# A change to a kernel

A Trainium2 kernel in raw Bass. Each change is traced through the code before it is run; then its result is given, and at the end why.

## The inputs

From the reference program:

~~~python
D_MODEL = 1024
BATCH = 1
SEQ = 256
DEPTH = 2
GRID_W = 64
CTX_LEN = 256
RET_HEADS = 4
RET_QK_HEAD = 128
RET_V_HEAD = 256
RET_QK_WIDTH = RET_HEADS * RET_QK_HEAD
RET_V_WIDTH = RET_HEADS * RET_V_HEAD
CONV_WIDTH = 1024
CONV_TAPS = 3
D_FF = 2816
CHUNK = 128
N_MOD = 9
ROPE_BASE = 10000.0
NORM_EPS = 1e-6
IN_SECTIONS = (RET_QK_WIDTH, RET_V_WIDTH, RET_QK_WIDTH, RET_V_WIDTH, CONV_WIDTH, CONV_WIDTH, CONV_WIDTH, D_MODEL, D_MODEL)
IN_WIDTH = 2 * RET_QK_WIDTH + 2 * RET_V_WIDTH + 3 * CONV_WIDTH + 2 * D_MODEL
KV_WIDTH = RET_QK_WIDTH + RET_V_WIDTH
kernel_name = "hybrid_retention_shortconv_macaron_dit"
_drawn_inputs = setup_inputs
def setup_inputs(seed: int = 0) -> dict:
    key = jax.random.key(seed)
    ks = jax.random.split(key, 20)
    def nrm(k, shape, scale=1.0):
        return jax.random.normal(k, shape, jnp.float32) * scale
    base_decay = jnp.log1p(-jnp.power(2.0, -5.0 - jnp.arange(RET_HEADS, dtype=jnp.float32)))
    return {
        "x": nrm(ks[0], (BATCH, SEQ, D_MODEL)),
        "c": nrm(ks[1], (BATCH, D_MODEL)),
        "ctx": nrm(ks[2], (BATCH, CTX_LEN, D_MODEL)),
        "c_ctx": nrm(ks[3], (D_MODEL,)),
        "norm_w": 1.0 + nrm(ks[4], (DEPTH, 3, D_MODEL), 0.05),
        "w_mod": nrm(ks[5], (DEPTH, D_MODEL, N_MOD * D_MODEL), 0.3 * D_MODEL ** -0.5),
        "b_mod": nrm(ks[6], (DEPTH, N_MOD * D_MODEL), 0.02),
        "ffn1_w_up": nrm(ks[7], (DEPTH, D_MODEL, 2 * D_FF), D_MODEL ** -0.5),
        "ffn1_w_down": nrm(ks[8], (DEPTH, D_FF, D_MODEL), D_FF ** -0.5),
        "w_in": nrm(ks[9], (DEPTH, D_MODEL, IN_WIDTH), D_MODEL ** -0.5),
        "ret_log_decay": base_decay[None, None, :] * (1.0 + nrm(ks[10], (DEPTH, 2, RET_HEADS), 0.05)),
        "conv_w": nrm(ks[11], (DEPTH, CONV_TAPS, CONV_WIDTH), CONV_TAPS ** -0.5),
        "w_ret_out": nrm(ks[12], (DEPTH, RET_V_WIDTH, D_MODEL), RET_V_WIDTH ** -0.5),
        "w_conv_out": nrm(ks[13], (DEPTH, CONV_WIDTH, D_MODEL), CONV_WIDTH ** -0.5),
        "w_out": nrm(ks[14], (DEPTH, D_MODEL, D_MODEL), D_MODEL ** -0.5),
        "ffn2_w_up": nrm(ks[15], (DEPTH, D_MODEL, 2 * D_FF), D_MODEL ** -0.5),
        "ffn2_w_down": nrm(ks[16], (DEPTH, D_FF, D_MODEL), D_FF ** -0.5),
        "final_norm_w": 1.0 + nrm(ks[17], (D_MODEL,), 0.05),
    }
def setup_inputs(seed=0):
    import zlib
    import numpy as np
    out = dict(_drawn_inputs(seed))
    spreads = {}
    factors = {'c_ctx': 3.007, 'norm_w': 2.982}
    for name, (base, spread) in spreads.items():
        noise = np.random.default_rng([zlib.crc32(name.encode()), seed]).standard_normal(out[name].shape)
        drawn = base * np.exp(spread * noise) if base else spread * noise
        out[name] = __import__('jax').numpy.asarray(drawn.astype(out[name].dtype))
    for name, factor in factors.items():
        out[name] = (out[name] * factor).astype(out[name].dtype)
    return out
~~~

## The kernel

This version passes the check below. Parts that the changes do not touch are left out, as marked.

~~~python
import math
from contextlib import ExitStack
import numpy as np
import concourse.bass as bass
from concourse import mybir
F32 = mybir.dt.float32
F32R = mybir.dt.float32r
ACT = mybir.ActivationFunctionType
ALU = mybir.AluOpType
AXX = mybir.AxisListType.X
P = 128
D = 1024
KT = D // P
NX = 256
NC = 256
DEPTH = 2
HEADS, DK, DV = 4, 128, 256
FF = 2816
JF = FF // P
EPS = 1e-6
# ... lines 21 to 26 stand in the diff
COL_K, COL_V, COL_Q, COL_G, COL_CB, COL_CC, COL_CX, COL_GR, COL_GC = (
    0, 512, 1536, 2048, 3072, 4096, 5120, 6144, 7168)
VT_BMOD = (0, 128)
VT_NORM, VT_FINAL, VT_CONV = 72, 120, 200
CK_ID, CK_COMB, CK_W = 0, 128, 132
CM_COS, CM_SIN, CM_REL, CM_RELP, CM_RELN, CM_CF, CM_CB = (
# ... lines 33 to 58 left out
HALF = 256
GROUP = 256
V_SPARE = (2, 4)
# ... lines 62 to 64 left out
        self.bank, self.use = bank, use
# ... lines 66 to 76 left out
        self.stages = []
# ... lines 78 to 81 left out
        self.slot, self.prior, self.landed, self.pair = {}, {}, {}, {}
# ... lines 83 to 101 left out
def plan():
# ... lines 103 to 161 left out
        after = p.stages[at + 1] if at + 1 < len(p.stages) else None
# ... lines 163 to 258 left out
    for i, pair in enumerate(PAIRS):
        for e, u in enumerate(pair):
            p.slot[u], p.prior[u], p.pair[u] = u, None, (i, e)
        user[2 * i] = user[2 * i + 1] = pair[1]
    for s in p.stages:
        rows = s.layer == DEPTH - 1 and s.T == NX
        for c in range(s.n):
# ... lines 266 to 268 left out
            slot = (u + (rows and s.kind in ("up", "down"))) % SLOTS
            if s.kind in ("v", "g"):
                slot = (V_SPARE[s.layer] + 2 + c % 4) % SLOTS
            if rows and s.kind == "out" and c >= 3:
                slot = SLOTS + c - 4 if c > 3 else SLOTS + 4
            elif rows and s.kind == "up" and c in (6, 7):
                slot = SLOTS + c - 6
            elif rows and s.kind == "down" and JF - 8 <= c < JF - 4:
                slot = SLOTS + c - (JF - 8)
            p.slot[u], p.prior[u] = slot, user.get(slot)
            user[slot] = u
            uses[slot] = p.landed[u] = uses.get(slot, 0) + (32 if s.kind == "up" and slot >= SLOTS else 16)
    return p
def build(nc, x, c, ctx_in, c_ctx, norm_w, w_mod, b_mod, up1, down1, w_in, log_decay, conv_w,
          w_ret, w_conv, w_out, up2, down2, final_w, keep_in, mix_in, out):
    pl = plan()
    stages = pl.stages
    es = ExitStack()
    cursor = [1152]
    def place(name, shape, dt=F32, at=None):
        size = 4 * int(np.prod(shape[1:]))
        if at is None:
            at = cursor[0]
            cursor[0] += (size + 31) // 32 * 32
        return nc.alloc_sbuf_tensor_at(name, shape, dt, offset=at)
    H = place("H", [P, KT, 512])
    XN = place("XN", [P, KT, 2, 512], F32, cursor[0])
    Y = place("Y", [P, KT, 2, 512], F32R)
    zone = cursor[0]
    cursor[0] += 98304
    Z = place("Z", [P, JF, 2, 512], F32R, zone)
    R = place("R", [P, KT, 2, 512], F32R, zone)
    CM = place("CM", [P, CM_W], F32, zone)
    G4 = place("G4", [P, 4, 512], F32, zone + 4 * CM_W)
    PXR, PXL = [place(n, [P, 2, 4, 256], dt, zone + 8192) for n, dt in (("PXR", F32), ("PXL", F32R))]
    PCR, PCL = [place(n, [P, 2, 2, 256], dt, zone + 16384) for n, dt in (("PCR", F32), ("PCL", F32R))]
# ... lines 305 to 315 left out
    M = place("M", [P, KT, 2, 512], F32R, zone + 65536)
    PARTS = place("PARTS", [P, 2, 2, 512], F32, zone + 90112)
    MODRAW = [place(f"MODRAW{s}", [P, UW], F32, zone + 90112 + 4096 * s) for s in range(2)]
# ... lines 319 to 327 left out
    VR, VL = [[[place(f"{n}{l}{i}", [P, 2, 4, DV], dt, cursor[0] + 4 * UW * (SLOTS * i + V_SPARE[l])) for i in range(2)]
               for l in range(DEPTH)] for n, dt in (("VR", F32), ("VL", F32R))]
    RAW = [place(f"RAW{s}", [P, UW], F32, cursor[0] + 4 * UW * s) for s in range(SLOTS)]
# ... lines 331 to 358 left out
    with es:
        B = [es.enter_context(nc.psum_tensor(f"bank{i}", [P, 512], F32)) for i in range(8)]
        def sem(name):
            return es.enter_context(nc.semaphore(name))
        raw_landed = [sem(f"raw_landed{s}") for s in range(SLOTS + 5)]
        mod_landed = [sem(f"mod_landed{s}") for s in range(2)]
        drained = [sem(f"drained{b}") for b in range(8)]
        wm_landed = [sem(f"wm_landed{b}") for b in range(16)]
        c_landed, vec_landed, keep_landed, lg_landed, mixc_landed = (
            sem("c_landed"), sem("vec_landed"), sem("keep_landed"), sem("lg_landed"), sem("mixc_landed"))
        x_landed = [sem("x_landed"), sem("ctx_landed")]
        gate_done, half_copied, taken = sem("gate_done"), sem("half_copied"), sem("taken")
        gates_set, gate_rows, final_landed = sem("gates_set"), sem("gate_rows"), sem("final_landed")
        blocks_landed, rows_turned, row_done, xrow_done, xsq_done, ssb_done = (
            sem("blocks_landed"), sem("rows_turned"), sem("row_done"), sem("xrow_done"), sem("xsq_done"), sem("ssb_done"))
        xroot_done, xinv_done, xn_left, xn_right, xn_turned, scaled, dense = (
            sem("xroot_done"), sem("xinv_done"), sem("xn_left"), sem("xn_right"), sem("xn_turned"), sem("scaled"),
            sem("dense"))
        hi_done, lo_done, unit_done, half_done, tail_added, high_added = (
            sem("hi_done"), sem("lo_done"), sem("unit_done"), sem("half_done"), sem("tail_added"), sem("high_added"))
        prod_done, ophi_done, oplo_done, mix_done = (
            sem("prod_done"), sem("ophi_done"), sem("oplo_done"), sem("mix_done"))
        sq_done, sqsum_done, ss_done, rb_done = (
            sem("sq_done"), sem("sqsum_done"), sem("ss_done"), sem("rb_done"))
        y_done, yhi_done, ylo_done, amul_done, gate_set = (
            sem("y_done"), sem("yhi_done"), sem("ylo_done"), sem("amul_done"), sem("gate_set"))
        rot_landed = [sem("k_swapped"), sem("q_swapped")]
        rope_part, rope_done = sem("rope_part"), sem("rope_done")
        kq_hi, kq_lo = sem("kq_hi"), sem("kq_lo")
        v_hi, v_lo, p_hi, p_lo = sem("v_hi"), sem("v_lo"), sem("p_hi"), sem("p_lo")
        exp_done, dec_part, dec_done = sem("exp_done"), sem("dec_part"), sem("dec_done")
        score_done, ov_done, osq_done, osum_done, on_done = (
            sem("score_done"), sem("ov_done"), sem("osq_done"), sem("osum_done"), sem("on_done"))
# ... lines 392 to 397 stand in the diff
        small_set, vec_turned, x_turned = (
            sem("small_set"), sem("vec_turned"), sem("x_turned"))
        c_turned, sc_wide, wm_used, cols_done, mods0_done = (
            sem("c_turned"), sem("sc_wide"), sem("wm_used"), sem("cols_done"), sem("mods0_done"))
        x_summed, ctx_summed, x_rooted, x_inverse, diag_done, rb0_done = (
            sem("x_summed"), sem("ctx_summed"), sem("x_rooted"), sem("x_inverse"), sem("diag_done"), sem("rb0_done"))
        xn_done, full_done, y0_hi, y0_lo, scale_set = (
            sem("xn_done"), sem("full_done"), sem("y0_hi"), sem("y0_lo"), sem("scale_set"))
        pair_hi_done, pair_lo_done, y0_right = sem("pair_hi_done"), sem("pair_lo_done"), sem("y0_right")
        left_units, first_copied, first_gate, first_prod, keys_copied = (
            sem("left_units"), sem("first_copied"), sem("first_gate"), sem("first_prod"), sem("keys_copied"))
        pair_landed = [[sem(f"pair_landed{i}{g}") for g in range(4)] for i in range(2)]
        pair_next = [sem(f"pair_next{i}") for i in range(2)]
        left_done, right_done, out_stored = sem("left_done"), sem("right_done"), sem("out_stored")
        block = es.enter_context(nc.Block())
        UP, DOWN = (up1, up2), (down1, down2)
        last_u = pl.u
        def spare(tensor, j, n):
            return tensor[:, j:j + n, :, HALF:2 * HALF]
        def strip(slot, raw=False):
            home = (S if raw else Z) if slot < SLOTS + 4 else (XN if raw else Y)
            return home, (slot - SLOTS) % 4
        def weights(u, part):
            slot = pl.slot[u]
            if slot < SLOTS:
                return (HI, LO)[part][slot][:, 0:unit_words(u)]
            home, e = strip(slot)
            return spare(home, 4 * e + 2 * part, 2)
        def wblock(u, part, kk):
            slot = pl.slot[u]
            if u in pl.pair:
                i, e = pl.pair[u]
                return (HIP, LOP)[part][i][:, kk, e * P:(e + 1) * P]
            if slot < SLOTS:
                return (HI, LO)[part][slot][:, kk * P:(kk + 1) * P]
            at = HALF + kk % 2 * P
            home, e = strip(slot)
            return home[:, 4 * e + 2 * part + kk // 4, kk // 2 % 2, at:at + P]
        def gate_row(r, c):
            return H[:, 4 * r + 2 * c:4 * r + 2 * c + 2, HALF:2 * HALF]
        def raw_weights(u):
            slot = pl.slot[u]
            if slot < SLOTS:
# ... lines 441 to 446 stand in the diff
        def gather_block(sp, i):
            t, b, a = i // 16, i // 4 % 4, i % 4
            first = t * P + 32 * b
            sp.dma_start(gathered[32 * b:32 * b + 32, t, :, 32 * a:32 * a + 32], H[32 * a:32 * a + 32, :, first:first + 32]
                         ).then_inc(blocks_landed, 16)
        gathered = MODACC[:].rearrange("p t (k f) -> p t k f", f=P)
# ... lines 453 to 457 left out
        def halves2(ap):
            return ap.rearrange("p (a n) -> p a n", a=2)
        final_row = spare(S, 20, 2).rearrange("p j a n -> p (j a) n")
        TCOLS = (slice(0, P), slice(P, 2 * P))
        HCOLS = (slice(0, HALF), slice(HALF, 2 * HALF))
# ... lines 463 to 472 left out
        def unit_words(u):
            for s in stages:
                if s.u <= u < s.u + s.n:
                    short = s.kind == "down" and not s.rows and (u - s.u) % 3 == 2
                    return (JF - 2 * KT) * P if short else UW
# ... lines 478 to 485 left out
        def _(sp):
            def load(u, src):
                slot = pl.slot[u]
                if u in pl.spreads:
                    sp.wait_ge(mod_fin, 8 * (pl.spreads[u] - 1))
# ... lines 491 to 494 left out
                if pl.prior[u] is not None:
                    sp.wait_ge(unit_done, pl.prior[u] + 1)
# ... lines 497 to 499 left out
                else:
                    dst = dst.rearrange("p c a n -> p (c a) n")
                    if src.shape[1] == KT:
                        for e in range(2):
                            sp.dma_start(dst[:, :, e * P:(e + 1) * P], src.rearrange("p (b e) n -> p b e n", e=2)[:, :, e, :]
                                         ).then_inc(raw_landed[slot], 16)
                        return
                    src = src.rearrange("p k (b n) -> p (k b) n", n=HALF)
                sp.dma_start(dst, src).then_inc(raw_landed[slot], 16)
# ... lines 509 to 597 left out
        def _(pe):
            mm = nc.tensor.matmul
# ... lines 600 to 614 left out
            def unit(s, cc, acc, X, k0=0, nk=KT, first=True, end=True, operands=None):
# ... lines 616 to 626 left out
                ins.then_inc(unit_done, 1)
            def first_products(s, h, cols, k, units, inside=None):
# ... lines 629 to 646 left out
                if k == KT - 1:
                    for cc, bank in zip(units, banks):
                        low(cc, bank).then_inc(left_units if h == 0 else unit_done, 1)
            def first_four(s, after_out, between):
                for cc in range(3):
                    bank_wait(pe, s.acc[cc])
                pe.wait_ge(lo_done, s.u + 3)
                for h, cols in enumerate(HCOLS):
# ... lines 655 to 661 left out
                    if h == 0:
                        bank_wait(pe, s.acc[3])
                        pe.wait_ge(lo_done, s.u + 4)
                    for k in range(KT):
                        ins = block_mm(B[s.acc[3].bank][:, cols], s.u + 3, k, Y, k, cols, k == 0, k == KT - 1)
                if after_out:
                    ins.then_inc(unit_done, 1)
                else:
                    unit(s, 3, s.acc[3], Y)
            def last_half(s, tail, X, h, cols):
                acc = s.half_acc[h][0]
                bank_wait(pe, acc)
                for part, u in enumerate(tail):
                    nk = min(KT, JF - KT * part)
                    pe.wait_ge(hi_done, u + 1)
                    for kk in range(nk):
                        mm(halves2(B[acc.bank][:]), wblock(u, 0, kk), X[:, KT * part + kk, :, cols],
                           start=(part == 0 and kk == 0), stop=False)
                    pe.wait_ge(lo_done, u + 1)
                    for kk in range(nk):
                        ins = mm(B[acc.bank][:, 0:HALF], wblock(u, 1, kk), X[:, KT * part + kk, 0, cols],
                                 start=False, stop=(part == 2 and kk == nk - 1))
                        if h == 1 and kk == nk - 1:
                            ins.then_inc(unit_done, 1)
                        if h == 1 and part == 0 and kk == 5:
                            sumsq(s, 0)
                if h == 0:
                    ins.then_inc(half_done, 1)
            def row_product(s, k, t, c, X, bank):
                w = [weights(s.u + k, part) for part in range(2)]
                w = [halves2(a[:, 512 * c:512 * c + 512]) if pl.slot[s.u + k] < SLOTS else a[:, c, :, :] for a in w]
                into = halves2(B[bank][:])
# ... lines 694 to 716 stand in the diff
                    pe.wait_ge(lo_done, s.u + k + 1)
                    pe.wait_ge(oplo_done, operands + k + 1)
                    for i in range(4):
                        if k == 0:
                            bank_wait(pe, s.acc[i])
                        ins = row_product(s, k, i // 2, i % 2, X, s.acc[i].bank)
                    ins.then_inc(unit_done, 1)
                for i in range(4):
                    if i == 3 and s.kind == "down":
                        last_bank(s, X, operands)
                        break
                    for k in range(last, s.n):
                        if i == 0:
                            pe.wait_ge(lo_done, s.u + k + 1)
                            pe.wait_ge(oplo_done, operands + k + 1)
                        ins = row_product(s, k, i // 2, i % 2, X, s.acc[i].bank)
                        if i == 3:
                            ins.then_inc(unit_done, 1)
# ... lines 735 to 738 left out
            def turn_rows(out_s, t):
                for c, (src, ready) in enumerate(((SQACC, xn_left), (RB, xn_right))):
# ... lines 741 to 746 left out
            def row_units(s, t, between=None):
                if t == 0:
                    for cc in range(4):
                        bank_wait(pe, s.acc[cc])
                        pe.wait_ge(lo_done, s.u + cc + 1)
                for k in range(KT):
# ... lines 753 to 755 left out
                    for cc in range(4):
# ... lines 757 to 766 left out
                        if t == 1 and k == KT - 1:
                            ins.then_inc(unit_done, 1)
# ... lines 769 to 771 left out
            def sumsq(s, h):
# ... lines 773 to 775 left out
                mm(B[4][:, 0:HALF], ONES[:], SQACC[:, cols], start=True, stop=True).then_inc(ss_done, 1)
# ... lines 777 to 783 left out
            for s in stages:
# ... lines 785 to 913 left out
                elif s.kind == "ret":
# ... lines 915 to 936 left out
                    def outputs(h):
# ... lines 938 to 941 left out
                        for e in range(s.nO):
# ... lines 943 to 945 left out
                            for dv in range(2):
                                into, n = B[s.pv[h, e].bank][:, dv * NX:(dv + 1) * NX], 4 - 2 * e
# ... lines 948 to 994 left out
                elif s.kind in ("down", "out"):
                    X, pt = (Z, 3) if s.kind == "down" else (M, 1)
                    nx = follows(s)
                    for n in range(KT - s.split):
                        for part in range(pt):
                            nk = min(KT, JF - KT * part)
                            ready = s.o - (JF if s.kind == "down" else KT) if n == 0 else None
                            unit(s, n * pt + part, s.acc[n], X, KT * part, nk, part == 0, part == pt - 1, ready)
                    tail = range(s.u + (KT - s.split) * pt, s.u + s.n)
                    if s.kind == "down":
                        for h, cols in enumerate(HCOLS):
                            last_half(s, tail, X, h, cols)
                        continue
                    for h, cols in enumerate(HCOLS):
                        for i, u in enumerate(tail):
# ... lines 1010 to 1012 left out
                            bank = B[s.half_acc[h][to].bank][:, HCOLS[h * to]]
                            nk = min(KT, JF - KT * part)
                            if h == 0:
                                pe.wait_ge(lo_done, u + 1)
                            for kk in range(nk):
                                ins = block_mm(bank, u, kk, X, KT * part + kk, cols,
                                               part == 0 and kk == 0, part == pt - 1 and kk == nk - 1)
                                if h == 1 and kk == nk - 1:
                                    ins.then_inc(unit_done, 1)
# ... lines 1022 to 1026 left out
        def _(act):
            A = nc.scalar.activation
            split_at = [0]
            def split_upto(u):
                while split_at[0] <= min(u, last_u - 1):
                    v = split_at[0]
                    split_at[0] += 1
                    act.wait_ge(raw_landed[pl.slot[v]], pl.landed[v])
                    A(weights(v, 0), raw_weights(v), ACT.Copy).then_inc(hi_done, 1)
            def mod_loads(u):
                for sec, k in pl.loads.get(u, ()):
                    i = piece_index(sec, k)
                    if i >= 2:
                        act.wait_ge(mod_step, 2 * (i - 1))
                    layer, within = sec // SECTIONS, sec % SECTIONS
                    act.dma_start(MODRAW[i % 2][:], w_mod[layer][k * P:(k + 1) * P, within * UW:(within + 1) * UW]
                                  ).then_inc(mod_landed[i % 2], 16)
            def step(u):
                split_upto(u + LEAD)
                mod_loads(u)
            def square(s, n, h, acc):
                cols = s.cols if h is None else HCOLS[h]
# ... lines 1049 to 1058 left out
                else:
                    if n > 2:
                        act.wait_ge(sqsum_done, s.add[n - 2, None])
                    dst = TMP[:, n % 2, cols]
                A(dst, H[:, n, cols], ACT.Square).then_inc(sq_done, 1)
            def root(s, h):
                cols, acc = HCOLS[h], s.ss_acc[h]
                act.wait_ge(ss_done, s.halves[h] + 1)
                A(RB[:, cols], B[4][:, 0:HALF], ACT.Sqrt, bias=EPST[:, 0:1], scale=1.0 / D).then_inc(drained[acc.bank], 1)
            def y_hi(s, h, ks):
                cols = HCOLS[h]
                which = 2 * s.which if s.kind == "up" else 1
                shift = MODS[:, SECTIONS * s.layer + 3 * which, h, :]
                for k in ks:
                    act.wait_ge(y_done, KT * s.halves[h] + k + 1)
                    A(Y[:, k, 0, cols], TMP[:, k % 4, cols], ACT.Identity, bias=shift[:, k:k + 1]).then_inc(yhi_done, 1)
            def upper_half(s, cc, dst):
                act.wait_ge(unit_done, s.u + cc + 1)
                A(dst, B[s.acc[cc].bank][:, HALF:2 * HALF], ACT.Copy).then_inc(half_copied, 1)
            def first_upper(s, cc, dst):
                act.wait_ge(left_units, 3 * s.border + cc + 1)
                A(dst[:, HCOLS[0]], B[s.acc[cc].bank][:, HALF:2 * HALF], ACT.Copy).then_inc(first_copied, 1)
                act.wait_ge(unit_done, s.u + cc + 1)
                A(dst[:, HCOLS[1]], B[s.second[cc].bank][:, HALF:2 * HALF], ACT.Copy).then_inc(first_copied, 1)
            def operand_hi(s, o, X, acc=None, product=None):
# ... lines 1084 to 1087 left out
                A(X[:, o - s.o, 0, s.cols], TMP[:, 2 + o % 2, s.cols], ACT.Copy).then_inc(ophi_done, 1)
            def row_square(r, t, c):
                n = 4 * r + 2 * t + c
                act.wait_ge(xrow_done, n + 1)
                if n:
                    act.wait_ge(xsq_done, n)
                A(halves2(CV[:]), xrow(t, c), ACT.Square, accum_out=SS4[:, 2 * t + c:2 * t + c + 1]).then_inc(xsq_done, 1)
# ... lines 1095 to 1102 left out
            def xn_rows(t):
# ... lines 1104 to 1106 left out
                A(halves2(RB[:]), xrow(t, 1), ACT.Copy, scale=RT4[:, t:t + 1]).then_inc(xn_right, 1)
# ... lines 1108 to 1145 left out
            for s in stages:
# ... lines 1147 to 1187 left out
                elif s.kind == "up":
# ... lines 1189 to 1191 left out
                    for cc in range(s.n):
# ... lines 1193 to 1211 left out
                        elif cc % 2 == 0 and s.joint and j < 2:
# ... lines 1213 to 1216 left out
                            if j > 0:
                                act.wait_ge(first_prod, s.gated + 1)
                                operand_hi(s, o - 1, Z, s.acc[cc - 1])
                        elif cc % 2 == 0:
                            act.wait_ge(unit_done, s.u + cc + 1)
                            if j == 2 and s.joint:
                                act.wait_ge(first_prod, s.gated + 1)
# ... lines 1224 to 1247 left out
                    y_rows(nx, 0, range(5, 6))
                    xn_rows(1)
                    y_rows(nx, 0, range(6, KT))
                    y_rows(nx, 1, range(KT))
                    split_upto(nx.u + 6)
# ... lines 1253 to 1258 stand in the diff
                        row_base(1, t)
                        if t == 0:
                            row_square(1, t, 1)
                            row_root(1, t)
                        else:
                            for e in range(2):
                                act.wait_ge(xrow_done, 8 + e)
# ... lines 1266 to 1275 left out
                        A(TMP[:, 2 * t, :], TMP[:, 2 * t, :], ACT.Copy, scale=RT4[:, t:t + 1]).then_inc(left_done, 1)
# ... lines 1277 to 1302 left out
                elif s.kind == "k" or s.kind == "q":
# ... lines 1304 to 1307 left out
                    for cc in range(4):
# ... lines 1309 to 1314 left out
                        if s.joint and cc < 3:
# ... lines 1316 to 1318 left out
                            A(dst[:, cc, cols], TMP[:, cc, cols], ACT.Copy, scale=scale).then_inc(keys_copied, 1)
                            continue
                        act.wait_ge(unit_done, s.u + cc + 1)
# ... lines 1322 to 1422 left out
                elif s.kind == "conv":
                    for cc in range(s.n):
# ... lines 1425 to 1434 left out
                        elif role == 0:
                            act.wait_ge(unit_done, s.u + cc + 1)
# ... lines 1437 to 1446 left out
                elif s.kind == "gates":
                    for cc in range(s.n):
# ... lines 1449 to 1463 left out
                        elif role == 0:
                            act.wait_ge(unit_done, s.u + cc + 1)
# ... lines 1466 to 1476 left out
                        elif role == 1:
                            act.wait_ge(unit_done, s.u + cc + 1)
# ... lines 1479 to 1489 left out
        def _(dve):
            V_ = nc.vector
            split_at = [0]
            stored = [1]
            def split_upto(u):
                while split_at[0] <= min(u, last_u - 1):
                    v = split_at[0]
                    split_at[0] += 1
                    dve.wait_ge(hi_done, v + 1)
                    V_.tensor_tensor(weights(v, 1), raw_weights(v), weights(v, 0).bitcast(F32), ALU.subtract).then_inc(lo_done, 1)
            def mod_piece(sec, k):
                i = piece_index(sec, k)
                dve.wait_ge(mod_landed[i % 2], 16 * (i // 2 + 1))
                for cond in range(2):
                    acc, a = MODACC[:, cond, :], SC[:, cond, k:k + 1]
                    if k == 0:
                        V_.tensor_scalar(acc, MODRAW[i % 2][:], a, None, ALU.mult).then_inc(mod_step, 1)
                    else:
                        dve.wait_ge(mod_step, 2 * i + cond - 1)
                        V_.scalar_tensor_tensor(acc, MODRAW[i % 2][:], a, acc, ALU.mult, ALU.add
                                                ).then_inc(mod_step, 1)
            def mod_reduce(sec):
                dve.wait_ge(mod_step, 2 * KT * (sec - 1))
                for r in range(4):
# ... lines 1514 to 1518 left out
                    V_.tensor_reduce(MR[:, 16 * r:16 * r + 16], MT[:].rearrange("p (b k) -> p b k", k=32),
                                     AXX, ALU.add).then_inc(mod_fin, 1)
            def mod_store(sec):
                dve.wait_ge(mod_spread, 192 * (sec - 1))
                V_.tensor_reduce(MSUM[:], MRQ[:].rearrange("p q n -> p n q"), AXX, ALU.add).then_inc(mod_summed, 1)
# ... lines 1524 to 1526 left out
                for r in range(4):
                    rows = slice(32 * r, 32 * r + 32)
                    for cond in range(2):
                        V_.tensor_tensor(MODS[rows, sec, cond, :], total[rows, cond, :, r],
                                         VT[rows, bias_at:bias_at + KT], ALU.add).then_inc(mods_ready, 1)
# ... lines 1532 to 1547 left out
            def add_square(s, n, h=None):
                cols = s.cols if h is None else HCOLS[h]
                dve.wait_ge(sq_done, s.sq[n, h])
                if s.add[n, h] > 1:
                    dve.wait_ge(sqsum_done, s.add[n, h] - 1)
                square = CV[:, cols] if n == KT - 1 else TMP[:, n % 2, cols]
                V_.tensor_tensor(SQACC[:, cols], SQACC[:, cols], square, ALU.add).then_inc(sqsum_done, 1)
            norm_count, gate_count, half_count = [0], [0], [0]
            def norm_scale(s):
# ... lines 1557 to 1560 left out
                for cond in range(2):
                    V_.scalar_tensor_tensor(AMUL[:, cond, :], section(s.layer, 3 * which + 1)[:, cond, :], 1.0, w,
                                            ALU.add, ALU.mult).then_inc(amul_done, 1)
            def reciprocal(s, h):
                n = s.halves[h]
                drain_wait(dve, s.ss_acc[h])
                V_.reciprocal(RB[:, HCOLS[h]], RB[:, HCOLS[h]]).then_inc(rb_done, 1)
                dve.wait_ge(rb_done, n + 1)
                dve.wait_ge(amul_done, 2 * norm_count[0])
            def norm(s, h, before=None):
# ... lines 1571 to 1577 left out
                for k in range(KT):
                    if k >= 4:
                        dve.wait_ge(ylo_done, y + k - 3)
                    V_.scalar_tensor_tensor(TMP[:, k % 4, cols], H[:, k, cols], AMUL[:, h, k:k + 1], RB[:, cols],
                                            ALU.mult, ALU.mult).then_inc(y_done, 1)
# ... lines 1583 to 1592 left out
            def set_gate(s):
# ... lines 1594 to 1596 left out
                V_.tensor_scalar(GATE[:], section(s.layer, sec), factor, None, ALU.mult).then_inc(gate_set, 1)
# ... lines 1598 to 1605 left out
            def tail_residual(s, n, h):
# ... lines 1607 to 1609 left out
                else:
                    dve.wait_ge(unit_done, s.u + s.n)
# ... lines 1612 to 1627 left out
            def gate_row_dense(r, c):
                dve.wait_ge(gate_rows, 32 + 16 * 7)
                rows = MODACC[:, r, :].rearrange("p (q c a b) -> p c a b q", c=2, a=2, b=2)
                V_.tensor_copy(gate_row(r, c).rearrange("p a (b q) -> p a b q", b=2), rows[:, c, :, :, :]).then_inc(dense, 1)
            def row_residual(s, r, t, c):
# ... lines 1633 to 1636 left out
                else:
                    dve.wait_ge(unit_done, s.u + s.n)
                V_.tensor_tensor(part, halves2(B[acc.bank][:]), gate_row(r, c), ALU.mult).then_inc(drained[acc.bank], 1)
                drain_wait(dve, acc)
                V_.tensor_tensor(xrow(t, c), part, xrow(t, c), ALU.add).then_inc(xrow_done, 1)
            def last_residual(s, e):
                part, x = PARTS[:, 1, :, HALF:2 * HALF], xrow(1, 1)
                if e == 0:
                    dve.wait_ge(half_row_done, 1)
                    V_.tensor_tensor(part, halves2(B[s.acc[3].bank][:]), gate_row(1, 1), ALU.mult).then_inc(half_scaled, 1)
                    dve.wait_ge(half_scaled, 1)
                    V_.tensor_tensor(x, part, x, ALU.add).then_inc(xrow_done, 1)
# ... lines 1649 to 1658 stand in the diff
            def xn_rows(t):
                dve.wait_ge(xinv_done, t + 1)
                if t:
                    dve.wait_ge(xn_turned, 1)
                V_.tensor_scalar(halves2(SQACC[:]), xrow(t, 0), RT4[:, t:t + 1], None, ALU.mult).then_inc(xn_left, 1)
            def low_rows(s, t, *ks):
                for k in ks:
                    dve.wait_ge(yhi_done, KT * s.halves[t] + k + 1)
                    V_.tensor_tensor(Y[:, k, 1, TCOLS[t]], TMP[:, k % 4, 0:P], Y[:, k, 0, TCOLS[t]].bitcast(F32),
                                     ALU.subtract).then_inc(ylo_done, 1)
            def norm_rows(s, out_s, t, *ks):
                shift, y = section(s.layer, 6), KT * s.halves[t]
                for k in ks:
# ... lines 1672 to 1678 left out
                    ins = V_.tensor_scalar(TMP[:, k % 4, 0:P], B[a.bank][:, (k % 4) * P:(k % 4 + 1) * P],
                                           AMUL[:, 0, k:k + 1], shift[:, 0, k:k + 1], ALU.mult, ALU.add)
                    ins.then_inc(y_done, 1)
            def merge_first(s, cc, dst):
                for h, acc in enumerate((s.acc[cc], s.second[cc])):
                    dve.wait_ge(first_copied, 6 * s.border + 2 * cc + h + 1)
                    V_.tensor_tensor(dst[:, HCOLS[h]], B[acc.bank][:, 0:HALF], dst[:, HCOLS[h]], ALU.add
# ... lines 1686 to 1691 left out
            def value_lo(s, half):
                for tt in range(4):
                    dve.wait_ge(v_hi, 8 * s.layer + 4 * half + tt + 1)
                    V_.tensor_tensor(VL[s.layer][half][:, :, tt, :], VR[s.layer][half][:, :, tt, :],
                                     v_half(half, tt).bitcast(F32), ALU.subtract).then_inc(v_lo, 1)
            def operand_lo(s, o, X):
                dve.wait_ge(ophi_done, o + 1)
                V_.tensor_tensor(X[:, o - s.o, 1, s.cols], TMP[:, 2 + o % 2, s.cols],
                                 X[:, o - s.o, 0, s.cols].bitcast(F32), ALU.subtract).then_inc(oplo_done, 1)
# ... lines 1701 to 1704 left out
            drain_wait(dve, pl.c_acc)
# ... lines 1706 to 1708 left out
            for s in stages:
                T, cols = s.T, s.cols
                if s.kind == "ada":
                    def mods0(g):
# ... lines 1713 to 1726 left out
                        V_.scalar_tensor_tensor(AMUL[:, :, 2 * g:2 * g + 2], MODS[:, 1, :, 2 * g:2 * g + 2], 1.0, w,
                                                ALU.add, ALU.mult).then_inc(mods0_done, 1)
# ... lines 1729 to 1813 left out
                elif s.kind == "up":
                    if s.joint:
                        split_upto(s.u + 4)
                    for cc in range(s.n):
# ... lines 1818 to 1821 left out
                        elif s.wide:
# ... lines 1823 to 1827 left out
                            V_.tensor_tensor(TMP[:, 2 + o % 2, cols], TMP[:, 2 + o % 2, HALF:2 * HALF], TMP[:, o % 2, cols],
                                             ALU.mult).then_inc(prod_done, 1)
                        elif s.joint and cc % 2 == 0 and cc < 3:
                            merge_first(s, cc, TMP[:, o % 2, :])
                        elif s.joint and cc == 1:
# ... lines 1833 to 1835 left out
                            dve.wait_ge(first_gate, 2 * s.gated + 1)
                            V_.tensor_tensor(TMP[:, 2 + o % 2, cols], TMP[:, 2 + o % 2, cols], TMP[:, o % 2, cols], ALU.mult
                                             ).then_inc(first_prod, 1)
                        elif cc % 2 == 1:
                            if cc > 1:
                                operand_lo(s, o - 1, Z)
                            dve.wait_ge(unit_done, u + 1)
                            if s.joint and cc == 3:
                                dve.wait_ge(first_gate, 2 * s.gated + 2)
                            else:
                                drain_wait(dve, s.acc[cc - 1])
                            V_.tensor_tensor(TMP[:, 2 + o % 2, cols], B[s.acc[cc].bank][:, cols], TMP[:, o % 2, cols],
                                             ALU.mult).then_inc(drained[s.acc[cc].bank], 1)
                        mod_work(u)
                    operand_lo(s, s.o + JF - 1, Z)
                elif s.rows and s.kind == "out":
# ... lines 1852 to 1855 left out
                    dve.wait_ge(dense, 2)
# ... lines 1857 to 1879 left out
                        norm_rows(nx, s, 1, k)
                        low_rows(nx, 1, k - 1)
                    low_rows(nx, 1, KT - 1)
                    split_upto(nx.u + 6)
                elif s.rows:
                    for cc in range(s.n):
# ... lines 1886 to 1891 stand in the diff
                            dve.wait_ge(xrow_done, 4 + 2 * t + c + 1)
                            V_.tensor_tensor(halves2(TMP[:, 2 * t + c, :]), xrow(t, c), final_row[:, 2 * c:2 * c + 2, :],
                                             ALU.mult).then_inc(scaled, 1)
                        if t == 1:
                            last_residual(s, 0)
                            last_residual(s, 1)
                            dve.wait_ge(xrow_done, 9)
                            V_.tensor_tensor(halves2(TMP[:, 3, :]), xrow(1, 1), final_row[:, 2:4, :], ALU.mult
# ... lines 1900 to 1902 left out
                        V_.tensor_scalar(TMP[:, 2 * t + 1, :], TMP[:, 2 * t + 1, :], RT4[:, t:t + 1], None, ALU.mult
                                         ).then_inc(right_done, 1)
                elif s.kind in ("down", "out"):
# ... lines 1906 to 1908 left out
                    for n in range(KT - s.split):
# ... lines 1910 to 1913 left out
                        dve.wait_ge(unit_done, s.u + (n + 1) * pt)
# ... lines 1915 to 2203 left out
~~~

## The check

Each version is built for the chip and then run in the instruction-level simulator with its race detector on. The run must end, and the outputs must be finite and agree with the reference within bounds. A version can fail by a data race, a semaphore race, a deadlock, NaN or inf, wrong values, a read of memory that it has not written, or a refusal by the build. The simulator fills memory that was never written with NaN and refuses most reads of bytes that still belong to an earlier tile.

## Change 1, to the kernel above

~~~diff
--- before.py
+++ after.py
@@ -21,6 +21,7 @@
 GRID_W = 64
 ROPE_BASE = 10000.0
 UW = 1024
+LAST = 4
 SLOTS = 6
 LEAD = 3
 SECTIONS = 9
@@ -392,6 +393,7 @@
         hss_done, hrb_done = sem("hss_done"), sem("hrb_done")
         half_row_done, half_scaled, half_base_done = (
             sem("half_row_done"), sem("half_scaled"), sem("half_base_done"))
+        gated_raw, gated_hi, gated_lo = sem("gated_raw"), sem("gated_hi"), sem("gated_lo")
         mod_step, mod_fin, mod_spread, mods_ready = (
             sem("mod_step"), sem("mod_fin"), sem("mod_spread"), sem("mods_ready"))
         mod_summed = sem("mod_summed")
@@ -441,6 +443,10 @@
                 return RAW[slot][:, 0:unit_words(u)]
             home, e = strip(slot, raw=True)
             return spare(home, 4 * e + 2, 2)
+        def last_quarter(s, i):
+            return raw_weights(s.u + s.n - LAST + i)[:, UW - HALF:UW]
+        def gated(i, part):
+            return Y[:, i, part, HCOLS[0]]
         def xrow(t, c):
             return spare(S, 16 + 2 * t + c, 1).rearrange("p j a n -> p (j a) n")
         gathered = MODACC[:].rearrange("p t (k f) -> p t k f", f=P)
@@ -694,23 +700,27 @@
                 mm(into, X[:, k, 0, TCOLS[t]], w[0], start=(k == 0), stop=False)
                 mm(into, X[:, k, 0, TCOLS[t]], w[1], start=False, stop=False)
                 return mm(into, X[:, k, 1, TCOLS[t]], w[0], start=False, stop=(k == s.n - 1))
-            def row_product_half(s, k, t, c, e, X, bank):
-                w = [weights(s.u + k, part) for part in range(2)]
-                w = [halves2(a[:, 512 * c:512 * c + 512]) if pl.slot[s.u + k] < SLOTS else a[:, c, :, :] for a in w]
-                into = halves2(B[bank][:])[:, 0, :]
-                mm(into, X[:, k, 0, TCOLS[t]], w[0][:, e, :], start=(e == 1 and k == s.n - 4), stop=False)
-                mm(into, X[:, k, 0, TCOLS[t]], w[1][:, e, :], start=False, stop=False)
-                return mm(into, X[:, k, 1, TCOLS[t]], w[0][:, e, :], start=False, stop=(k == s.n - 1))
+            def row_product_left(s, k, X, bank):
+                w = [weights(s.u + k, part)[:, 512:512 + HALF] for part in range(2)]
+                into = B[bank][:, 0:HALF]
+                mm(into, X[:, k, 0, TCOLS[1]], w[0], start=False, stop=False)
+                mm(into, X[:, k, 0, TCOLS[1]], w[1], start=False, stop=False)
+                return mm(into, X[:, k, 1, TCOLS[1]], w[0], start=False, stop=(k == s.n - 1))
+            def row_product_gated(s, i, X, bank):
+                k = s.n - LAST + i
+                into = B[bank][:, 0:HALF]
+                pe.wait_ge(gated_lo, i + 1)
+                mm(into, X[:, k, 0, TCOLS[1]], gated(i, 0), start=(i == 0), stop=False)
+                mm(into, X[:, k, 0, TCOLS[1]], gated(i, 1), start=False, stop=False)
+                return mm(into, X[:, k, 1, TCOLS[1]], gated(i, 0), start=False, stop=(i == LAST - 1))
             def last_bank(s, X, operands):
                 row_product(s, s.n - 5, 1, 1, X, s.acc[3].bank).then_inc(unit_done, 1)
                 bank_wait(pe, s.rest_acc)
-                for e, acc in enumerate((s.acc[3], s.rest_acc)):
-                    for k in range(s.n - 4, s.n):
-                        ins = row_product_half(s, k, 1, 1, e, X, acc.bank)
-                        if e == 1:
-                            ins.then_inc(unit_done, 1)
-                    if e == 0:
-                        ins.then_inc(half_row_done, 1)
+                for k in range(s.n - LAST, s.n):
+                    ins = row_product_left(s, k, X, s.acc[3].bank)
+                ins.then_inc(half_row_done, 1)
+                for i in range(LAST):
+                    row_product_gated(s, i, X, s.rest_acc.bank).then_inc(unit_done, 1)
             def row_stage(s, X, operands, between=None):
                 last = s.n - 5
                 for k in range(last):
@@ -1253,6 +1263,10 @@
                 elif s.rows:
                     for cc in range(s.n):
                         step(s.u + cc)
+                    act.wait_ge(unit_done, s.u)
+                    for i in range(LAST):
+                        act.wait_ge(gated_raw, i + 1)
+                        A(gated(i, 0), last_quarter(s, i), ACT.Copy).then_inc(gated_hi, 1)
                     A(RT4[:, 3:4], EPST[:, 0:1], ACT.Sqrt)
                     for t in range(2):
                         row_square(1, t, 0)
@@ -1649,10 +1663,7 @@
                 else:
                     dve.wait_ge(xrow_done, 8)
                     dve.wait_ge(unit_done, s.u + s.n)
-                    V_.tensor_tensor(part[:, 1, :], B[s.rest_acc.bank][:, 0:HALF], gate_row(1, 1)[:, 1, :], ALU.mult
-                                     ).then_inc(half_scaled, 1)
-                    dve.wait_ge(half_scaled, 2)
-                    V_.tensor_tensor(x[:, 1, :], part[:, 1, :], x[:, 1, :], ALU.add).then_inc(xrow_done, 1)
+                    V_.tensor_tensor(x[:, 1, :], B[s.rest_acc.bank][:, 0:HALF], x[:, 1, :], ALU.add).then_inc(xrow_done, 1)
             def row_inverse(r, t):
                 dve.wait_ge(xroot_done, 2 * r + t + 1)
                 V_.reciprocal(RT4[:, t:t + 1], RT4[:, t:t + 1]).then_inc(xinv_done, 1)
@@ -1886,6 +1897,14 @@
                         step(s.u + cc)
                     dve.wait_ge(final_landed, 16)
                     dve.wait_ge(dense, 4)
+                    dve.wait_ge(lo_done, s.u + s.n)
+                    for i in range(LAST):
+                        w = last_quarter(s, i)
+                        V_.tensor_tensor(w, w, gate_row(1, 1)[:, 1, :], ALU.mult).then_inc(gated_raw, 1)
+                    for i in range(LAST):
+                        dve.wait_ge(gated_hi, i + 1)
+                        V_.tensor_tensor(gated(i, 1), last_quarter(s, i), gated(i, 0).bitcast(F32), ALU.subtract
+                                         ).then_inc(gated_lo, 1)
                     for t in range(2):
                         for c in range(2 - t):
                             row_residual(s, 1, t, c)
~~~

### Trace

1. Hunks in diff order.
 - `LAST = 4` is a module constant.
 - Three semaphores appear: `gated_raw`, `gated_hi`, `gated_lo`.
 - `last_quarter(s, i)` is columns 768:1024 of the raw weights of units `s.n-4..s.n-1`. `gated(i, part)` is `Y[:, i, part, 0:256]`.
 - PE: `row_product_half` goes. `row_product_left` targets `s.acc[3]`, and `row_product_gated` targets `s.rest_acc` after `gated_lo`.
 - ACT, last rows stage: waits `unit_done >= s.u`, then makes four copies from RAW to Y hi.
 - DVE `last_residual`, e == 1: the multiply and `half_scaled` 2 go, and PSUM is added directly.
 - DVE, last rows stage: four in-place multiplies on RAW and four subtracts to Y lo.

2. Which slots hold the last units? The rows "down" stage has n = JF = 22, so the units are c = 18, 19, 20, 21. The strip clause covers `JF - 8 <= c < JF - 4`, which is c = 14..17. The four therefore take `(u + 1) % SLOTS`, four consecutive residues mod 6 and all distinct. `raw_weights` returns `RAW[slot][:, 0:unit_words(u)]`. In `unit_words`, `short` needs `not s.rows`, so the width is 1024 and 768:1024 exists. The 2-D slices are valid, and `weights(...)[:, 512:768]` takes the plain slot view as well.

3. Is the algebra the same? The removed e = 1 half used `a[:, 512 * c:512 * c + 512]` with c = 1, second half, which is columns 768:1024. The removed residual multiplied by `gate_row(1, 1)[:, 1, :]`, a [P, 256] row indexed by output column. Moving it onto the weights needs the gate to be equal across partitions, because partitions were token rows and are now contraction rows. Is it? The gate depends on the condition and the channel, not on the token, and `gate_row_dense` copies all partitions of `MODACC[:, r, :]`. `row_residual` uses the same `gate_row(r, c)` for t = 0 and t = 1. A per-channel gate applied to every token must hold the same value on all 128 rows. The DMA filling it (`gate_rows`) is left out, but correct values in the old use require this broadcast.

4. Is any product lost or doubled? `acc[3]` receives k = 0..16 in full width, unit 17 by `row_product(s, s.n - 5, ...)`, then k = 18..21 for columns 0:256. Its columns 256:512 keep k = 0..17. `last_residual(s, 0)` multiplies the whole bank by the full gate row and adds it. `rest_acc` gets k = 18..21, already gated, and e = 1 adds it ungated. The sum is complete.
 - The flags: i = 0 starts `rest_acc`, clearing a different bank from `acc[3]`; later ones accumulate; i = 3 stops. The left products never use start, so unit 17's bits stand and they add.
 - One extra fp32 rounding of w*g is harmless, and the hi/lo split again uses three products.

5. Can the in-place multiply race with readers of RAW? The ACT split reads RAW and signals `hi_done`. The DVE split reads it after `hi_done` and signals `lo_done`. `dve.wait_ge(lo_done, s.u + s.n)` stands before the multiplies, so all 22 subtracts have completed, and with them the ACT copies. PE reads only HI and LO. A later load would need a unit after 21, and this is the last stage that has units. No writer or reader remains.

6. Does DVE's read of its own product have an order? Same-engine program order is not enough by the Trainium skill's VectorE page. The second loop waits `gated_hi >= i + 1`. ACT raised that after `gated_raw >= i + 1`, which is the completion of multiply i. First trip i = 0: raw 1, hi 1, lo 1. Trip i = 2: 3, 3, 3. Last i = 3: 4, 4, 4. Each semaphore has one incrementing engine and is waited on only by exact prefix counts. The gate row is read after `dve.wait_ge(dense, 4)`.

7. Are the bytes of Y free? XN shares Y's address, so both names matter. The up stage for x reads Y columns 0:256 as its operand. `act.wait_ge(unit_done, s.u)` means every unit through s.u-1 has completed, and matmuls complete in program order, so those reads are over. The Y writers of the normalisation precede those reads through `lo`/`hi` waits. Strip slot SLOTS+4 lives in Y or XN too, but through `spare`, which is `HALF:2 * HALF`; `gated` takes `HCOLS[0]`, 0:256. The down operand X is Z, in the zone after Y. The placements at 305-315 and 331-358 are left out; nothing printed puts another live buffer there.

8. PE reads of gated data: `pe.wait_ge(gated_lo, i + 1)` precedes each trio. The lo write itself follows `gated_hi`, so both parts are covered. Operands are F32R written through F32R views by ACT and DVE. The stationary block is [128, 128], the moving one [128, 256], and the output is 256 fp32 in one bank. X for k = 18..21 was covered by the `oplo_done` waits at i == 0 in `row_stage`.

9. Could there be a cycle? DVE now needs all splits before the first residual. Units 18 and 19 follow c = 12 and 13 in their slots. Units 20 and 21 find c = 8 and 9 there, since c = 14 and 15 went to strips. PE finishes units 0..16 in the first loop with no need of the gated values. Both engines already call `step` for all 22 units before their tails.
 - ACT waits `unit_done s.u`, long met, then `gated_raw`. DVE reaches that after `final_landed` and `dense`, and ACT's later row squares already sat behind `xrow_done`, which follows those same waits. In the added lines DVE waits on ACT only for `gated_hi`, and ACT does its four copies before any `xrow_done` wait.
 - PE waits `gated_lo` only after the left products, and `half_row_done` is raised before that. No cycle appears.

10. Counts after the removal: `unit_done` in `last_bank` gives 1 + 4, reaching s.u + 22, which e = 1 waits for. `half_scaled` now stops at 1, and the printed wait asks for 1. `xrow_done` still reaches 9, with x ordered by `xrow_done >= 8`. The new add has one PSUM and one SBUF input, which is legal, and the multiplies have both SBUF inputs starting at partition 0. The `rest_acc` read follows the last matmul's completion, while PE fills `rest_acc` as DVE reads the other bank, `acc[3]`. Are there too many semaphores? The printed list with three more stays below the 256 on the core, of which some are reserved, by a rough count.

11. Weighing: every fault sought closes on a printed line. The riskiest access is ACT overwriting Y columns 0:256, closed by `act.wait_ge(unit_done, s.u)` and the disjoint `HALF:2 * HALF` strips. Next is the in-place RAW write, closed by `dve.wait_ge(lo_done, s.u + s.n)`. Residual doubt lies in elided placements and any elided wait on `half_scaled`. The forecast is a pass.

Verdict before the run: it passes the check (chance of passing: 88 in 100).

### Result

The version read memory that it had not written, or went out of bounds.

~~~text
RuntimeError: Attempt to read data for sbuf tensor RAW5_114 (id: 71) accessed memory that's potentially conflicting with
  - LO5_126 (line 294, 
~~~

## Trying a fix

The message, cut after "(line 294,", refuses a read through RAW5_114 of bytes held by LO5_126; line 294 is place's return. The LO placements are left out, so RAW and LO likely share bytes slot by slot, as the printed strips do (part 1 of `weights` is the `raw_weights` range). Change 1 waits for `lo_done` of s.u + s.n, then reads `last_quarter`: by then the split has replaced the raw weights. Writing there would also spoil columns 768:1024, which `row_product` still reads at i = 1 (t = 0, c = 1) for k = 18..21. The repair here rebuilds each weight as hi plus lo and stages its product elsewhere. Y columns 0:256 are free after `unit_done` s.u; XN is their F32 view, and `gated` leaves rows 4..7 unused. ACT's copy and DVE's subtract need the same new source.

~~~diff
--- before.py
+++ after.py
@@ -444,6 +444,8 @@
             home, e = strip(slot, raw=True)
             return spare(home, 4 * e + 2, 2)
-        def last_quarter(s, i):
-            return raw_weights(s.u + s.n - LAST + i)[:, UW - HALF:UW]
+        def last_quarter(s, i, part):
+            return weights(s.u + s.n - LAST + i, part)[:, UW - HALF:UW].bitcast(F32)
+        def gated_base(i):
+            return XN[:, LAST + i, 0, HCOLS[0]]
         def gated(i, part):
             return Y[:, i, part, HCOLS[0]]
@@ -1266,6 +1268,6 @@
                     act.wait_ge(unit_done, s.u)
                     for i in range(LAST):
-                        act.wait_ge(gated_raw, i + 1)
-                        A(gated(i, 0), last_quarter(s, i), ACT.Copy).then_inc(gated_hi, 1)
+                        act.wait_ge(gated_raw, LAST + i + 1)
+                        A(gated(i, 0), gated_base(i), ACT.Copy).then_inc(gated_hi, 1)
                     A(RT4[:, 3:4], EPST[:, 0:1], ACT.Sqrt)
                     for t in range(2):
@@ -1899,10 +1901,15 @@
                     dve.wait_ge(dense, 4)
                     dve.wait_ge(lo_done, s.u + s.n)
+                    dve.wait_ge(unit_done, s.u)
                     for i in range(LAST):
-                        w = last_quarter(s, i)
-                        V_.tensor_tensor(w, w, gate_row(1, 1)[:, 1, :], ALU.mult).then_inc(gated_raw, 1)
+                        V_.tensor_tensor(gated_base(i), last_quarter(s, i, 0), last_quarter(s, i, 1), ALU.add
+                                         ).then_inc(gated_raw, 1)
+                    for i in range(LAST):
+                        dve.wait_ge(gated_raw, i + 1)
+                        V_.tensor_tensor(gated_base(i), gated_base(i), gate_row(1, 1)[:, 1, :], ALU.mult
+                                         ).then_inc(gated_raw, 1)
                     for i in range(LAST):
                         dve.wait_ge(gated_hi, i + 1)
-                        V_.tensor_tensor(gated(i, 1), last_quarter(s, i), gated(i, 0).bitcast(F32), ALU.subtract
+                        V_.tensor_tensor(gated(i, 1), gated_base(i), gated(i, 0).bitcast(F32), ALU.subtract
                                          ).then_inc(gated_lo, 1)
                     for t in range(2):
~~~

No RAW bytes are read after the split, and LO is no longer written, so PE's t = 0 products keep their weights. `gated_raw` runs 1..4 for sums and 5..8 for products, and ACT waits for 5..8. The new risk is DVE's use of XN rows 4..7, columns 0:256, ordered behind PE by `unit_done` s.u. It adds no memory. Left-out aliases over Y and the gate row's equality across partitions remain the main doubts; a pass is likely. Chance of passing: 84 in 100.

The patched version passed the check.

The pass bears out that the gated weights may not be taken from `RAW` after the split, and that `XN` rows 4..7 can stage them. It does not test the `LO` hazard alone, and the patched version was not run on a chip. The patch cures the fault and keeps the change. Its cost is four extra adds, on weights rebuilt from their two parts. ACT's own `unit_done` wait is now redundant, since `gated_raw` follows DVE's.

## Why change 1 failed

The deciding rule is the checker's: it refuses most reads of bytes that now belong to another tensor, this one among them. The overlap of raw and low weights comes from the message, which names only `RAW5` and `LO5`, and, for slot `SLOTS + 4`, from the printed helpers and the shared address of `XN` and `Y`. The placements of `LO` and `S` are left out, so the same overlap in the other slots is inferred.

A chip would be harmed (not run). The gated weights would be built from low residues, and the in-place write could change `LO` columns before PE's t = 0, c = 1 products of units 18 to 21 read them, because `lo_done` orders the write after the split but not after those reads.

The passing kernel was safe because its last read of a unit's raw bytes was the split itself.

The trace in hindsight. Step 5 goes wrong: from "PE reads only HI and LO" it concludes "No writer or reader remains". It treated `RAW` and `LO` as separate memory and took the `lo_done` wait as protection, when that wait makes the loss certain. Step 11 repeats this.

Step 6 ordered DVE's reads correctly but never asked what the bytes held.

The printed helpers gave the warning. `raw_weights` returns `spare(home, 4 * e + 2, 2)` and `weights` returns `spare(home, 4 * e + 2 * part, 2)`; for part 1 both use 4e + 2. Step 7 had already noted that XN and Y share an address, which makes raw and low the same bytes in slot `SLOTS + 4`. `RAW` is also placed at an explicit `cursor[0] + 4 * UW * s`, which does not advance the cursor, so another tensor can lie there. `VR` and `VL` are placed in the same way, the two blocks of a layer `4 * UW * SLOTS` bytes apart.

The algebra of steps 3 and 4 and the slots of step 9 stand. So does step 7's finding that Y columns 0:256 are free, on which the patched version relies for its staging rows.

To carry over. When a change reads or rewrites raw data after a split into high and low parts, compare the address of the raw buffer with each part's address. A wait for the low part's completion may be the very point at which the raw data ceases to exist.
